# A change to a kernel

A Trainium2 kernel in Tile. Each change is traced through the code before it is run; then its result is given, and at the end why.

## The inputs

From the reference program:

~~~python
D_MODEL = 1024
BATCH = 1
SEQ = 2048
DEPTH = 1
MIX_WIDTH = D_MODEL
ATTN_HEAD_DIM = 64
ATTN_WIDTH = MIX_WIDTH // 2
ATTN_HEADS = ATTN_WIDTH // ATTN_HEAD_DIM
ATTN_KV_HEADS = ATTN_HEADS // 4
ATTN_KV_WIDTH = ATTN_KV_HEADS * ATTN_HEAD_DIM
WINDOW = 128
ATTN_BLOCK = 128
HGRN_KEY_DIM = 128
HGRN_WIDTH = MIX_WIDTH - ATTN_WIDTH
HGRN_HEADS = HGRN_WIDTH // HGRN_KEY_DIM
HGRN_VAL_DIM = HGRN_WIDTH // HGRN_HEADS
HGRN_KEY_WIDTH = HGRN_HEADS * HGRN_KEY_DIM
CHUNK = 64
IN_SPLITS = (ATTN_WIDTH, ATTN_KV_WIDTH, ATTN_KV_WIDTH, HGRN_KEY_WIDTH, HGRN_KEY_WIDTH, HGRN_WIDTH, HGRN_WIDTH)
IN_COLS = sum(IN_SPLITS)
IN_OFFSETS = tuple(int(s) for s in np.cumsum(IN_SPLITS)[:-1])
D_FF = ((8 * D_MODEL) // 3 + 255) // 256 * 256
CONV_WIDTH = 3
N_MOD = 6
EPS = 1e-6
kernel_name = "hymba_style_swa_sink_hgrn2_convffn_adaln"
_drawn_inputs = setup_inputs
def setup_inputs(seed: int = 0) -> dict:
    key = jax.random.key(seed)
    ks = jax.random.split(key, 18)
    f32 = jnp.float32
    def normal(k, shape, scale):
        return jax.random.normal(k, shape, f32) * scale
    def gain(k, shape):
        return 1.0 + 0.05 * jax.random.normal(k, shape, f32)
    return {
        "x": normal(ks[0], (BATCH, SEQ, D_MODEL), 1.0),
        "c": normal(ks[1], (BATCH, D_MODEL), 1.0),
        "ada_w": normal(ks[2], (DEPTH, D_MODEL, N_MOD * D_MODEL), 0.5 * D_MODEL ** -0.5),
        "ada_b": normal(ks[3], (DEPTH, N_MOD * D_MODEL), 0.02),
        "mix_norm_g": gain(ks[4], (DEPTH, D_MODEL)),
        "w_in": normal(ks[5], (DEPTH, D_MODEL, IN_COLS), D_MODEL ** -0.5),
        "b_in": normal(ks[6], (DEPTH, IN_COLS), 0.02),
        "attn_sinks": normal(ks[7], (DEPTH, ATTN_HEADS), 0.5),
        "attn_out_g": gain(ks[8], (DEPTH, ATTN_WIDTH)),
        "hgrn_lb_logits": normal(ks[9], (DEPTH + 1, HGRN_KEY_WIDTH), 0.5),
        "hgrn_out_g": gain(ks[10], (DEPTH, HGRN_WIDTH)),
        "w_out": normal(ks[11], (DEPTH, MIX_WIDTH, D_MODEL), MIX_WIDTH ** -0.5),
        "ffn_norm_g": gain(ks[12], (DEPTH, D_MODEL)),
        "w_up": normal(ks[13], (DEPTH, D_MODEL, 2 * D_FF), D_MODEL ** -0.5),
        "conv_w": normal(ks[14], (DEPTH, CONV_WIDTH, D_FF), CONV_WIDTH ** -0.5),
        "conv_b": normal(ks[15], (DEPTH, D_FF), 0.02),
        "w_down": normal(ks[16], (DEPTH, D_FF, D_MODEL), D_FF ** -0.5),
        "final_norm_g": gain(ks[17], (D_MODEL,)),
    }
def setup_inputs(seed=0):
    import zlib
    import numpy as np
    out = dict(_drawn_inputs(seed))
    spreads = {}
    factors = {'mix_norm_g': 4.266,
     'b_in': 4.078,
     'attn_sinks': 200.0,
     'attn_out_g': 25.741,
     'hgrn_lb_logits': 8.0,
     'hgrn_out_g': 7.74,
     'ffn_norm_g': 4.108,
     'conv_b': 26.143}
    for name, (base, spread) in spreads.items():
        noise = np.random.default_rng([zlib.crc32(name.encode()), seed]).standard_normal(out[name].shape)
        drawn = base * np.exp(spread * noise) if base else spread * noise
        out[name] = __import__('jax').numpy.asarray(drawn.astype(out[name].dtype))
    for name, factor in factors.items():
        out[name] = (out[name] * factor).astype(out[name].dtype)
    return out
~~~

## The kernel

This version passes the check below. Parts that the changes do not touch are left out, as marked.

~~~python
from contextlib import ExitStack
import concourse.bass as bass
import concourse.tile as tile
from concourse import mybir
from concourse.masks import make_identity
from concourse._compat import with_exitstack
F32 = mybir.dt.float32
F32R = mybir.dt.float32r
I32 = mybir.dt.int32
U32 = mybir.dt.uint32
AF = mybir.ActivationFunctionType
ALU = mybir.AluOpType
AX = mybir.AxisListType
PSUM = bass.MemoryType.PSUM
DRAM = bass.MemoryType.DRAM
P = 128
D = 1024
KT = D // P
KH = KT // 2
T = 2048
NB = T // P
EPS = 1e-6
GT = 512
NG = T // GT
BPG = GT // P
# ... lines 26 to 31 stand in the diff
        self.tc, self.engine, self.pinned = tc, engine, pinned
    def __getattr__(self, name):
        fn = getattr(self.engine, name)
        def call(*args, **kwargs):
            ins = fn(*args, **kwargs)
            if self.pinned[0]:
                self.tc.keep_in_program_order(ins)
            return ins
        return call
@with_exitstack
def kernel_body(ctx, tc, x, c, ada_w, ada_b, mix_norm_g, w_in, b_in, attn_sinks, attn_out_g,
                             hgrn_lb_logits, hgrn_out_g, w_out, ffn_norm_g, w_up, conv_w, conv_b, w_down,
                             final_norm_g, out):
    nc = tc.nc
    pinned = [False]
    V, S, G, TE, SY = (InOrder(tc, e, pinned) for e in (nc.vector, nc.scalar, nc.gpsimd, nc.tensor, nc.sync))
    x_v, out_v = x[0], out[0]
    ada_v = ada_w[0].rearrange("(k p) n -> p k n", p=P)
    win_v = w_in[0].rearrange("(k p) n -> p k n", p=P)
    wout_v = w_out[0].rearrange("(k p) n -> p k n", p=P)
    wup_v = w_up[0].rearrange("(k p) n -> p k n", p=P)
    wdn_v = w_down[0]
    const = ctx.enter_context(tc.tile_pool(name="const", bufs=1))
    dram = ctx.enter_context(tc.tile_pool(name="dram", bufs=1, space=DRAM))
    psp = ctx.enter_context(tc.tile_pool(name="psp", bufs=1, space=PSUM))
# ... lines 57 to 63 stand in the diff
        return psp.tile([P, 512], F32, tag=tag, bufs=BANKS[tag], name=name)
    turn = [0]
# ... lines 66 to 72 stand in the diff
        return wp.tile(shape, F32, tag="wraw", bufs=4, name=f"{nm}r")
    ident = const.tile([P, P], F32, name="ident")
    make_identity(nc, ident)
    ones = const.tile([P, 2], F32, name="ones")
    V.memset(ones, 1.0)
    S.activation(ones[:, 1:2], ones[:, 0:1], AF.Sigmoid)
    mhalf = const.tile([P, 8], F32, name="mhalf")
    V.memset(mhalf, -0.5)
    cols = const.tile([P, 208], F32, name="cols")
    names = {}
    def load_rows(eng, dst, specs, base):
        r = 0
        for nm, src, n, view in specs:
            d = dst[r:r + n, :]
            if view is not None:
                d = d.rearrange("r (g e) -> r g e", g=2)
            eng.dma_start(out=d, in_=src)
# ... lines 90 to 94 left out
    def col(nm, i=0, n=1):
        o = names[nm] + i
        return cols[:, o:o + n]
    modc = const.tile([P, 48], F32, name="modc")
    abm = const.tile([P, 4, KT], F32, name="abm")
    def mod_sums(eng, raw, ns, times=True):
        if times:
            eng.tensor_tensor(out=raw, in0=raw, in1=cond.unsqueeze(2).broadcast_to([P, KT, P]), op=ALU.mult)
        for n in ns:
            eng.tensor_tensor(out=raw[:, 0:n, :], in0=raw[:, 0:n, :], in1=raw[:, n:2 * n, :], op=ALU.add)
    def mod_col(ps, raw, n, by=None):
        for k in range(n):
            TE.matmul(ps, lhsT=raw[:, k, :], rhs=ones[:, 0:1] if by is None else by[:, k:k + 1], start=k == 0,
                      stop=k == n - 1)
    def mod_ab(slot, gname, shift0, scale0, k0, n):
        ks_ = slice(k0, k0 + n)
        V.scalar_tensor_tensor(out=abm[:, slot, ks_], in0=modc[:, scale0 + k0:scale0 + k0 + n], scalar=1.0,
                               in1=col(gname, k0, n), op0=ALU.add, op1=ALU.mult)
        V.tensor_copy(out=abm[:, slot + 1, ks_], in_=modc[:, shift0 + k0:shift0 + k0 + n])
    def rstd_of(pool, ss, n, width, nm):
        v = pool.tile([P, n], F32, tag="rs_v", bufs=4, name=f"rv_{nm}")
        G.tensor_scalar(out=v, in0=ss, scalar1=1.0 / width, scalar2=EPS, op0=ALU.mult, op1=ALU.add)
        r = pool.tile([P, n], F32, tag="rs_r", bufs=4, name=f"rr_{nm}")
        G.tensor_tensor(out=r, in0=v, in1=mhalf[:, 0:n], op=ALU.pow)
        return r
    def split(src, hi, lo, hi_eng=None, lo_eng=None):
        if hi_eng is V:
            V.tensor_copy(out=hi, in_=src)
        else:
            S.activation(hi, src, AF.Copy)
        (lo_eng or V).tensor_tensor(out=lo, in0=src, in1=hi.bitcast(F32), op=ALU.subtract)
    def norm_rows(pool, xt, nm, tag, bufs):
        ss = pool.tile([P, 2], F32, tag="ss", bufs=4, name=f"ss_{nm}")
        for i in range(2):
            junk = pool.tile([P, 512], F32, tag=tag, bufs=bufs, name=f"junk_{nm}_{i}")
            S.activation(junk, xt[i], AF.Square, accum_out=ss[:, i:i + 1])
        V.tensor_tensor(out=ss[:, 0:1], in0=ss[:, 0:1], in1=ss[:, 1:2], op=ALU.add)
        return rstd_of(pool, ss[:, 0:1], 1, D, nm)
    def modulate_k(pool, xn, slot, k, hhi, hlo, nm, tag, bufs, ps, hi_eng=None):
# ... lines 134 to 136 left out
        S.activation(hf, ps, AF.Identity, scale=abm[:, slot, k:k + 1], bias=abm[:, slot + 1, k:k + 1])
        split(hf, hhi[:, k, :], hlo[:, k, :], hi_eng)
    def mm3(ps, lh, ll, rh, rl, first, last):
        TE.matmul(ps, lhsT=lh, rhs=rh, start=first, stop=False)
        TE.matmul(ps, lhsT=lh, rhs=rl, start=False, stop=False)
        TE.matmul(ps, lhsT=ll, rhs=rh, start=False, stop=last)
# ... lines 143 to 145 left out
    def load_wout(pool, nh, kh):
        w = t_block(pool, 3 + 2 * nh + kh, f"wo{nh}{kh}")
        for q in range(2):
            k0 = kh * KH + 2 * q
# ... lines 150 to 153 left out
    with ExitStack() as mx:
# ... lines 155 to 157 left out
        su = setup.enter_context(tc.tile_pool(name="su", bufs=1))
# ... lines 159 to 161 left out
        SY.dma_start(out=rc, in_=rows_of(c[0]))
# ... lines 163 to 171 left out
        V.tensor_tensor(out=cond, in0=psC[:, 0:KT], in1=cond, op=ALU.mult)
        xs, xi = [], [None]
        ada0 = {}
        def load_x(b):
# ... lines 176 to 184 left out
            hs = [mt.tile([P, 512], F32, tag="q", bufs=4, name=f"x_{b}_{i}") for i in range(2)]
# ... lines 186 to 199 left out
        V.tensor_copy(out=cols[:, 0:nA], in_=psA[:, 0:nA])
        abg = su.tile([P, KT], F32, name="abg")
        V.scalar_tensor_tensor(out=abg, in0=col("ada_b", KT, KT), scalar=1.0, in1=col("mix_g", 0, KT), op0=ALU.add,
                               op1=ALU.mult)
# ... lines 204 to 228 left out
        def load_wq(pp, nm):
            ws = [w_tiles([P, KT, P], f"{nm}_{jj}") for jj in range(2)]
            for q in range(2):
# ... lines 232 to 236 left out
                for jj in range(2):
                    wh, wl = (t[:, kq, :].rearrange("p k (g e) -> p k g e", g=2) for t in ws[jj])
                    split(r[:, :, :, jj * 64:(jj + 1) * 64], wh, wl)
            return ws
        units = []
        for g in range(NG):
            def add(key, fn, a):
                units.append(((g,) + key, fn, a, f"w{g}_" + "_".join(str(e) for e in key)))
# ... lines 245 to 259 left out
        index = {u[0]: n for n, u in enumerate(units)}
# ... lines 261 to 270 left out
        for i in range(4):
            w0r.append(w_raw([P, KT, P], f"w0_{i}"))
            w0.append((su.tile([P, KT, P], F32R, name=f"w0h_{i}"), su.tile([P, KT, P], F32R, name=f"w0l_{i}")))
# ... lines 274 to 388 left out
        SY.dma_start(out=sink, in_=attn_sinks[0].partition_broadcast(P))
        nsink = m1.tile([P, 8], F32, name="nsink")
        V.tensor_scalar(out=nsink, in0=sink, scalar1=-1.0, scalar2=None, op0=ALU.mult)
        bi_bc = m1.tile([P, 512], F32, name="bi_bc")
        SY.dma_start(out=bi_bc, in_=b_in[0, 1792:2304].partition_broadcast(P))
        ip = su.tile([P, P], I32, name="ip")
        G.iota(ip, pattern=[[0, P]], base=0, channel_multiplier=1)
        it = su.tile([P, P], I32, name="it")
        G.iota(it, pattern=[[1, P]], base=0, channel_multiplier=0)
        ix = su.tile([P, P], I32, name="ix")
        V.tensor_tensor(out=ix, in0=ip, in1=it, op=ALU.bitwise_xor)
        fx = su.tile([P, P], F32, name="fx")
        V.tensor_copy(out=fx, in_=ix)
        fp = su.tile([P, P], F32, name="fp")
        V.tensor_copy(out=fp, in_=ip)
        ft = su.tile([P, P], F32, name="ft")
        V.tensor_copy(out=ft, in_=it)
        mc_q = m1.tile([P, P], U32, name="mc_q")
        V.tensor_tensor(out=mc_q, in0=ft, in1=fp, op=ALU.is_le)
        mc_s = m1.tile([P, P], F32, name="mc_s")
        V.tensor_tensor(out=mc_s, in0=fp, in1=ft, op=ALU.is_le)
        mp_s = m1.tile([P, P], F32, name="mp_s")
        V.tensor_tensor(out=mp_s, in0=fp, in1=ft, op=ALU.is_gt)
        up_s = su.tile([P, P], F32, name="up_s")
        V.tensor_tensor(out=up_s, in0=ft, in1=fp, op=ALU.is_gt)
# ... lines 414 to 417 left out
        V.tensor_single_scalar(out=ix, in_=ip, scalar=1, op=ALU.bitwise_and)
        V.tensor_copy(out=odd, in_=ix)
        V.tensor_scalar(out=even, in0=odd, scalar1=-1.0, scalar2=1.0, op0=ALU.mult, op1=ALU.add)
# ... lines 421 to 435 left out
        V.tensor_copy(out=diag, in_=ident)
        ones_r = m1.tile([P, P], F32R, name="ones_r")
        V.tensor_copy(out=ones_r, in_=ones[:, 0:1].broadcast_to([P, P]))
# ... lines 439 to 441 left out
        mt2 = mx.enter_context(tc.tile_pool(name="mt2", bufs=2, reuse_waits="tile"))
        qa = mx.enter_context(tc.tile_pool(name="qa", bufs=1, reuse_waits="tile"))
# ... lines 444 to 448 left out
        mt = hgp.enter_context(tc.tile_pool(name="mt", bufs=2, side="right", reuse_waits="tile"))
# ... lines 450 to 460 left out
        def mod_end():
            for k in range(KT):
                mod_ab(2, "ffn_g", 24, 32, k, 1)
            gp = bank("gates_t", "tp")
# ... lines 465 to 470 left out
        for g in range(NG):
            hhi, hlo = hh
            def after():
                if defer:
                    t = defer.pop(0)
                    if t % 4 == 0:
                        mod_cols()
                        part.append((t, mt2.tile([P, 4, P], F32, tag="part", bufs=1, name=f"part_{t}")))
                    raw = mt.tile([P, KT, P], F32, tag="ada", bufs=1, name=f"ada_{t}")
# ... lines 480 to 492 left out
            def proj_i():
                i_tok = mt.tile([P, BPG, 512], F32, tag="i_tok", bufs=1, name=f"itok_{g}")
                for pp in range(2):
                    ws = weights(g, "i", pp)
                    for bp in range(2):
                        ps = bank(f"ps_i{g}_{pp}_{bp}", "mm").rearrange("p (a b) -> p a b", a=2)
                        for bb in range(2):
                            b = 2 * bp + bb
                            bs = slice(b * P, (b + 1) * P)
                            for k in range(KT):
                                wh, wl = (t[:, k % 4, :] for t in ws[k // 4])
# ... lines 504 to 508 left out
            def proj_attn():
# ... lines 510 to 521 left out
                for pp in range(2):
                    ws = weights(g, "qp", pp)
                    for jj in range(2):
                        j = 2 * pp + jj
                        ps = proj(ws[jj], f"ps_q{g}_{j}")
                        lo = qa.tile([P, GT], F32R, tag="ql", bufs=2, name=f"ql_{g}_{j}")
# ... lines 528 to 545 left out
            def attention(qT, v_tok):
                st_, cm, osbs = {}, {}, {}
                def scores(u):
                    b, kvg = divmod(u, 2)
                    gb = g * BPG + b
                    bs = slice(b * P, (b + 1) * P)
# ... lines 552 to 569 left out
                    hs = slice(kvg * 4, kvg * 4 + 4)
# ... lines 571 to 573 left out
                    for j in range(4):
                        S.activation(comb[:, j, :], comb[:, j, :], AF.Exp, bias=st[:, 1, j:j + 1], scale=0.125,
                                     accum_out=st[:, 3, j:j + 1])
# ... lines 577 to 580 left out
                def values(u):
# ... lines 582 to 584 left out
                    hs = slice(kvg * 4, kvg * 4 + 4)
# ... lines 586 to 605 left out
                def finish(b):
                    gb = g * BPG + b
                    osf = osbs[b].rearrange("p h e -> p (h e)")
                    mo = mt2.tile([P, 4, P], F32, tag="mo", name=f"mo_{gb}")
                    ss = mt2.tile([P, 1], F32, tag="ss", bufs=4, name=f"ssa_{gb}")
                    S.activation(mo.rearrange("p a b -> p (a b)"), osf, AF.Square, accum_out=ss)
                    r = rstd_of(mt2, ss, 1, 512, f"a{gb}")
                    V.tensor_scalar(out=osf, in0=osf, scalar1=r, scalar2=None, op0=ALU.mult)
                    pst = bank(f"att_t{gb}", "at")
                    for k in range(4):
                        TE.transpose(pst[:, k * P:(k + 1) * P], osf[:, k * P:(k + 1) * P], ident)
                    V.tensor_tensor(out=mo, in0=pst.rearrange("p (a b) -> p a b", a=4),
                                    in1=col("ag", 0, 4).unsqueeze(2).broadcast_to([P, 4, P]), op=ALU.mult)
                    SY.dma_start(out=mix_d[g][:, b, 0:4, :], in_=mo)
# ... lines 620 to 648 left out
            def hg_scores(hs_):
# ... lines 650 to 658 left out
                def sums(h, hi, lo, label):
# ... lines 660 to 665 left out
                for h in hs_:
# ... lines 667 to 672 left out
                    raw = mt.tile([P, GT], F32, tag="ln", bufs=3, name=f"raw0_{g}_{h}")
# ... lines 674 to 677 left out
                    raw = mt.tile([P, GT], F32, tag="ln", bufs=3, name=f"raw1_{g}_{h}")[:, 0:GT // 2]
                    V.tensor_tensor(out=raw, in0=q2[:, :, 1], in1=k2[:, :, 0], op=ALU.mult)
                    split(raw, p1[h][:, 0, :], p1[h][:, 1, :], lo_eng=G)
                def scaled(h, w):
# ... lines 682 to 684 left out
                    ns = GT // (2 * w)
# ... lines 686 to 692 left out
                for h in hs_:
# ... lines 694 to 696 left out
                    raw = mt.tile([P, GT], F32, tag="ln", bufs=3, name=f"raw2_{g}_{h}")
# ... lines 698 to 705 left out
                while w <= 64:
                    for h in hs_:
                        q, k, at = qs[h], ks[h], ats[h]
# ... lines 709 to 744 left out
            def hg_state(hs_):
                st_in = {}
                for h in hs_:
                    nm = f"{g}_{h}"
                    hc = slice(h * P, (h + 1) * P)
                    ups = bank(f"U_{nm}", "hg").rearrange("p (a b) -> p a b", a=4)
# ... lines 751 to 755 left out
                    for cc in range(4):
                        dst = car if cc == 3 else mid[:, cc, :]
                        if st_in[h][cc] is None:
                            V.tensor_copy(out=dst, in_=ups[:, cc, :])
                        else:
                            V.scalar_tensor_tensor(out=dst, in0=st_in[h][cc], scalar=tots[h][:, cc:cc + 1],
                                                   in1=ups[:, cc, :], op0=ALU.mult, op1=ALU.add)
                    scar[h] = car
                for h in hs_:
                    nm = f"{g}_{h}"
                    hc = slice(h * P, (h + 1) * P)
                    ops = bank(f"ho_{nm}", "hg").rearrange("p (a b) -> p a b", a=4)
                    for cc in range(4):
                        cs = slice(cc * P, (cc + 1) * P)
                        s_in = st_in[h][cc]
                        TE.matmul(ops[:, cc, :], lhsT=ats[h][:, cc, :], rhs=i_tok[:, cc, hc], start=True,
                                  stop=s_in is None)
                        if s_in is not None:
                            TE.matmul(ops[:, cc, :], lhsT=qs[h][:, cs], rhs=s_in, start=False, stop=True)
                    on[h] = mt2.tile([P, 4, P], F32, tag="on", bufs=4, name=f"on_{nm}")
                    S.activation(on[h], ops, AF.Square)
                    ss = mt.tile([P, 4], F32, tag="ss4", bufs=4, name=f"ssh_{nm}")
                    V.tensor_reduce(out=ss, in_=on[h], axis=AX.X, op=ALU.add)
                    r = rstd_of(mt, ss, 4, P, f"h{nm}")
                    V.tensor_tensor(out=on[h], in0=ops, in1=r.unsqueeze(2).broadcast_to([P, 4, P]), op=ALU.mult)
            def hg_out(h, ps):
                nm = f"{g}_{h}"
                gt = gate_mul(mt2, ps, col("b_in", 18 + h), "gt", 2, f"g{nm}")
                pst = bank(f"otp_{nm}", "tp")
                for cc in range(4):
                    TE.transpose(pst[:, cc * P:(cc + 1) * P], on[h][:, cc, :], ident)
                V.scalar_tensor_tensor(out=gt, in0=pst, scalar=col("hg", h), in1=gt, op0=ALU.mult, op1=ALU.mult)
                SY.dma_start(out=mix_d[g][:, :, 4 + h, :], in_=gt.rearrange("p (b t) -> p b t", b=BPG))
# ... lines 789 to 799 left out
            weights(g, "i", 0, ahead=1)
            hg_scores((0, 1))
            i_tok = proj_i()
            hg_state((0, 1))
            for h in range(2, 4):
                proj_h(hg_q, h, "hq")
                after()
                proj_h(hg_f, h, "hf")
                after()
            weights(g, "k", 0)
            hg_scores((2, 3))
            hg_state((2, 3))
            if g + 1 < NG:
# ... lines 813 to 819 stand in the diff
            weights(g, "hg", 0)
            attention(*qkv)
            for h in range(4):
                proj_h(hg_out, h, "hg")
                if g + 1 < NG:
                    norm_x(xs[h], (g + 1) * BPG + h)
                after()
                if g + 1 == NG and h == 1:
                    wo = [[load_wout(tb, 0, kh) for kh in range(2)]]
            if g + 1 < NG:
                hh = new_h(f"{g + 1}")
# ... lines 831 to 843 stand in the diff
        turn[0] += 1
        return bank(name, ring[turn[0] % len(ring)])
    def w4(name, dt=F32, n=D):
        return wk.tile([P, n], dt, tag="w4", bufs=6, name=name)
    def w2(name):
        return wk.tile([P, GT], F32, tag="w2", bufs=2, name=name)
    def s_tile(nm):
        return sp.tile([P, 2, KH * P], F32, tag="s", name=nm)
    def flat(t):
        return t.rearrange("p k t -> p (k t)")
    def load_gate(i):
        t = gp_.tile([P, D], F32, tag="gate", name=f"gate{i}")
        SY.dma_start(out=t, in_=mod_f[i * D:(i + 1) * D].partition_broadcast(P))
        return t
    def load_mix(b):
        r = w_raw([P, KT, P], f"mr{b}")
        SY.dma_start(out=r, in_=mix_d[b // BPG][:, b % BPG, :, :])
        a = w_tiles([P, KT, P], f"m{b}")
        split(r, a[0], a[1])
        xt = w4(f"x1_{b}")
        SY.dma_start(out=xt, in_=x_v[b * P:(b + 1) * P, :])
        return a, xt
    def norm_block(b, xt):
        r = norm_rows(wk, [xt[:, i * 512:(i + 1) * 512] for i in range(2)], f"f{b}", "w2", 2)
        xn = w4(f"xn{b}")
        V.tensor_scalar(out=xn, in0=xt, scalar1=r, scalar2=None, op0=ALU.mult)
        return b, xn
    def turn_block(b, xn):
        hf = w4(f"hf{b}")
        for i in range(2):
            ps = acc(f"tpg{b}_{i}")
            for kk in range(KH):
                k = i * KH + kk
                TE.transpose(ps[:, kk * P:(kk + 1) * P], xn[:, k * P:(k + 1) * P], ident)
            for kk in range(KH):
                k = i * KH + kk
                S.activation(hf[:, k * P:(k + 1) * P], ps[:, kk * P:(kk + 1) * P], AF.Identity,
                             scale=abm[:, 2, k:k + 1], bias=abm[:, 3, k:k + 1])
        t0 = (b % 8) * P
        SY.dma_start(out=h2_d[b // 8][:, :, t0:t0 + P], in_=hf.rearrange("p (k t) -> p k t", k=KT))
    T_OF = {"B11": 0, "B21": 1, "T2": 2, "T3": 3, "T1": 4, "T4": 5, "B22": 6}
    tops = {}
    def new_t(hf_, keys):
        for key in keys:
            i = T_OF[key]
            tops[key] = t_block(t_pool(i), i, f"t{hf_}_{key}")
    def build_t(hf_, k, early, late, eng=G, lo_eng=V):
        rl = w_raw([P, 2, GT], f"tl{hf_}_{k}")
        SY.dma_start(out=rl, in_=h2_d[hf_][:, k, :].rearrange("p (c t) -> p c t", c=2))
        rh = w_raw([P, 2, GT], f"th{hf_}_{k}")
        SY.dma_start(out=rh, in_=h2_d[hf_][:, KH + k, :].rearrange("p (c t) -> p c t", c=2))
        tt = s_tile(f"tt{hf_}_{k}")
        def put(key, src):
            split(src, tops[key][0][:, k, :], tops[key][1][:, k, :], lo_eng=lo_eng)
        eng.tensor_tensor(out=tt[:, 0, :], in0=rl[:, 1, :], in1=rl[:, 0, :], op=ALU.subtract)
        eng.tensor_tensor(out=tt[:, 1, :], in0=rh[:, 1, :], in1=tt[:, 0, :], op=ALU.subtract)
        if early:
            put("B11", rl[:, 0, :])
            put("B21", rh[:, 0, :])
            put("T2", tt[:, 1, :])
        if late:
            eng.tensor_tensor(out=rl[:, 1, :], in0=rh[:, 1, :], in1=rl[:, 1, :], op=ALU.subtract)
            put("T3", rl[:, 1, :])
            put("T1", tt[:, 0, :])
            eng.tensor_tensor(out=tt[:, 1, :], in0=rh[:, 0, :], in1=tt[:, 1, :], op=ALU.subtract)
            put("T4", tt[:, 1, :])
            put("B22", rh[:, 1, :])
    halo = gp_.tile([P, NFF, 2], F32, name="halo")
    V.memset(halo, 0.0)
    def prep_up(hf_, ff):
        return prep_up_sums(*prep_up_raw(hf_, ff))
    def prep_up_raw(hf_, ff):
        nm = f"{hf_}_{ff}"
        raw = []
        for which in range(2):
            r = w_raw([P, KT, P], f"wu{nm}_{which}")
            c0 = which * FF + ff * P
            SY.dma_start(out=r, in_=wup_v[:, :, c0:c0 + P])
            raw.append(r)
        ru, rv = (flat(r).rearrange("p (a n) -> p a n", a=2) for r in raw)
        wu = w_tiles([P, KT, P], f"wus{nm}")
        split(raw[0], wu[0], wu[1])
        st = s_tile(f"s{nm}")
        G.tensor_tensor(out=st[:, 0, :], in0=rv[:, 0, :], in1=rv[:, 1, :], op=ALU.add)
        G.tensor_tensor(out=rv[:, 0, :], in0=ru[:, 0, :], in1=rv[:, 0, :], op=ALU.subtract)
        G.tensor_tensor(out=st[:, 1, :], in0=st[:, 0, :], in1=ru[:, 0, :], op=ALU.subtract)
        wv = w_tiles([P, KT, P], f"wvs{nm}")
        split(raw[1], wv[0], wv[1])
        return nm, ru, st, wu, wv
    def prep_up_sums(nm, ru, st, wu, wv):
        ws = (sp.tile([P, KT, P], F32R, tag="sh", name=f"ws{nm}h"), sp.tile([P, KT, P], F32R, tag="sl", name=f"ws{nm}l"))
        split(st, flat(ws[0]).rearrange("p (a n) -> p a n", a=2), flat(ws[1]).rearrange("p (a n) -> p a n", a=2))
        G.tensor_tensor(out=st[:, 1, :], in0=ru[:, 1, :], in1=st[:, 1, :], op=ALU.subtract)
        w4_ = (sp.tile([P, KH, P], F32R, tag="s4h", name=f"w4{nm}h"), sp.tile([P, KH, P], F32R, tag="s4l", name=f"w4{nm}l"))
        split(st[:, 1, :], flat(w4_[0]), flat(w4_[1]))
        def part(w, i):
            return tuple(t[:, i * KH:(i + 1) * KH, :] for t in w)
        return {"A11": part(wu, 0), "A12": part(wu, 1), "S3": part(wv, 0), "A22": part(wv, 1), "S1": part(ws, 0),
                "S2": part(ws, 1), "S4": w4_}
    PRODUCTS = {1: ("A11", "B11"), 2: ("A12", "B21"), 3: ("S4", "B22"), 4: ("A22", "T4"), 5: ("S1", "T1"),
                6: ("S2", "T2"), 7: ("S3", "T3")}
    def up(hf_, ff, ws, order):
        nm = f"{hf_}_{ff}"
        ub = w4(f"ub{nm}", n=2 + HT)
        vv = w4(f"v{nm}").rearrange("p (c t) -> p c t", c=2)
        u2 = w2(f"u2{nm}")
        uc = ub[:, 2:2 + HT].rearrange("p (c t) -> p c t", c=2)
        V.tensor_copy(out=ub[:, 0:2], in_=halo[:, ff, :])
        def add(dst, ps, other):
            V.tensor_tensor(out=dst, in0=ps, in1=other, op=ALU.add)
        sums = [("s1", (1,), lambda d: S.activation(u2, d[1], AF.Copy)),
                ("c11", ("s1", 2), lambda d: add(uc[:, 0, :], d[2], u2)),
                ("u2", ("c11", 6), lambda d: add(u2, d[6], u2)),
                ("u3", ("u2", 7), lambda d: add(vv[:, 0, :], d[7], u2)),
                ("c22", ("u3", 5), lambda d: add(vv[:, 1, :], d[5], vv[:, 0, :])),
                ("u4", ("u3", 5), lambda d: add(u2, d[5], u2)),
                ("c21", ("c22", 4), lambda d: add(vv[:, 0, :], d[4], vv[:, 0, :])),
                ("c12", ("u4", 3), lambda d: add(uc[:, 1, :], d[3], u2))]
        done = {}
        for pr in order:
            a, b = PRODUCTS[pr]
            (wh, wl), (th, tl) = ws[a], tops[b]
            ps = acc(f"ps_u{nm}_{pr}")
            for k in range(KH):
                mm3(ps, wh[:, k, :], wl[:, k, :], th[:, k, :], tl[:, k, :], k == 0, k == KH - 1)
            done[pr] = ps
            for key, needs, fn in sums:
                if key not in done and all(n in done for n in needs):
                    fn(done)
                    done[key] = True
        V.tensor_copy(out=halo[:, ff, :], in_=ub[:, HT:HT + 2])
        cc = w4(f"cc{nm}")
        S.activation(cc, ub[:, 2:2 + HT], AF.Identity, scale=col("cw", 2 * NFF + ff), bias=col("cb", ff))
        V.scalar_tensor_tensor(out=cc, in0=ub[:, 1:1 + HT], scalar=col("cw", NFF + ff), in1=cc, op0=ALU.mult,
                               op1=ALU.add)
# ... lines 979 to 1043 stand in the diff
        ps = acc(f"ps_o{b}_{nh}")
        for k in range(KT):
            wh, wl = (t[:, k % KH, :] for t in wo[nh][k // KH])
            mm3(ps, ah[:, k, :], al[:, k, :], wh, wl, k == 0, k == KT - 1)
        ns = slice(nh * 512, (nh + 1) * 512)
        t = w2(f"ot{b}_{nh}")
        V.tensor_tensor(out=t, in0=ps, in1=gate[:, ns], op=ALU.mult)
        V.tensor_tensor(out=xt[:, ns], in0=t, in1=xt[:, ns], op=ALU.add)
    for b in range(NB):
        if b + 2 < NB:
            mixes.append(load_mix(b + 2))
        if b == 0:
            for b_ in range(2):
                out_mm(b_, 0)
        for nh in range(0 if b > 1 else 1, 2):
            out_mm(b, nh)
        xt = mixes[b][1]
        SY.dma_start(out=x1_d[b], in_=xt)
        prev, pend = pend, norm_block(b, xt)
        if prev is not None:
            turn_block(*prev)
        if b == 9:
            new_t(0, ("B11", "B21", "T2"))
        if 10 <= b < 14:
            build_t(0, b - 10, True, False)
    new_t(0, ("T3", "T1", "T4", "B22"))
# ... lines 1070 to 1133 stand in the diff
def kernel(**inputs):
    import numpy as _np
    import concourse.bacc as _bacc
    import concourse.tile as _tile
    from concourse import mybir as _mybir
    from concourse.bass_utils import run_bass_kernel_spmd as _run
    nc = _bacc.Bacc("TRN2", target_bir_lowering=False, num_devices=1)
    arrays, args = {}, []
    for name in _INS:
        a = _np.ascontiguousarray(inputs[name])
        arrays[f"in_{name}_dram"] = a
        args.append(nc.dram_tensor(f"in_{name}_dram", a.shape, _mybir.dt.from_np(a.dtype), kind="ExternalInput").ap())
    for i, (shape, dtype) in enumerate(_OUTS):
        dt = _mybir.dt.from_np(_np.dtype(dtype))
        args.append(nc.dram_tensor(f"out_{i}_dram", shape, dt, kind="ExternalOutput").ap())
# ... lines 1149 to 1151 left out
    got = tuple(r.results[0][f"out_{i}_dram"] for i in range(len(_OUTS)))
    return got[0]
~~~

## The check

Each version is built for the chip and then run in the instruction-level simulator with its race detector on. The run must end, and the outputs must be finite and agree with the reference within bounds. A version can fail by a data race, a semaphore race, a deadlock, NaN or inf, wrong values, a read of memory that it has not written, or a refusal by the build. The simulator fills memory that was never written with NaN and refuses most reads of bytes that still belong to an earlier tile. Tile gives a tile its slot at its first write; tiles of one tag take their slots in the order in which the code first writes them, while other ready work may be reordered; a deadlock over slots is found when the kernel is built.

## Change 1, to the kernel above

~~~diff
--- before.py
+++ after.py
@@ -26,6 +26,7 @@
 HT = 1024
 FF = 2816
 NFF = FF // P
+NJ = NFF // 2
 NEG = -1.0e30
 class InOrder:
     def __init__(self, tc, engine, pinned):
@@ -57,7 +58,10 @@
     mix_d = [dram.tile([P, BPG, KT, P], F32, name=f"mix_d{i}") for i in range(NG)]
     x1_d = [dram.tile([P, D], F32, name=f"x1_d{i}") for i in range(NB)]
     h2_d = [dram.tile([P, KT, HT], F32, name=f"h2_d{i}") for i in range(T // HT)]
-    act_d = [[dram.tile([P, HT], F32, name=f"act_d{i}_{ff}") for ff in range(NFF)] for i in range(T // HT)]
+    t_d = {key: dram.tile([P, KH, GT], F32, name=f"t_d{key}") for key in ("T1", "T2", "T3", "T4")}
+    act_d = [[dram.tile([P, 2, HT], F32, name=f"act_d{i}_{j}") for j in range(NJ)] for i in range(T // HT)]
+    wc_d = [[dram.tile([P, 4, 256], F32, name=f"wc_d{i}_{j}") for j in range(NJ)] for i in range(2)]
+    xf_d = [dram.tile([P, 2, 512], F32, name=f"xf_d{i}") for i in range(NB // 2)]
     mod_d = dram.tile([16, P], F32, name="mod_d")
     BANKS = {"mm": 3, "hg": 2, "at": 2, "tp": 1}
     def bank(name, tag):
@@ -66,7 +70,8 @@
     def spare(name, tags=("hg", "hg", "at", "at")):
         turn[0] += 1
         return bank(name, tags[turn[0] % len(tags)])
-    wp = ctx.enter_context(tc.tile_pool(name="wp", bufs=3))
+    early, late = ExitStack(), ExitStack()
+    wp = early.enter_context(tc.tile_pool(name="wp", bufs=3))
     def w_tiles(shape, nm):
         return (wp.tile(shape, F32R, tag="whi", name=f"{nm}h"), wp.tile(shape, F32R, tag="wlo", name=f"{nm}l"))
     def w_raw(shape, nm):
@@ -813,7 +818,7 @@
                 xs = [load_x((g + 1) * BPG + b) for b in range(BPG)]
             if g + 1 == NG:
                 hgp.close()
-                tb = ctx.enter_context(tc.tile_pool(name="tb", bufs=1, side="right", reuse_waits="tile"))
+                tb = late.enter_context(tc.tile_pool(name="tb", bufs=1, side="right", reuse_waits="tile"))
             after()
             qkv = proj_attn()
             after()
@@ -831,13 +836,13 @@
                 for k in range(KT):
                     modulate_k(mt, xs, 0, k, hh[0], hh[1], f"h{g + 1}", "ln", 3, spare(f"tp{g + 1}_{k}"), V)
         assert not defer and not part
-    tb2 = ctx.enter_context(tc.tile_pool(name="tb2", bufs=1, reuse_waits="tile"))
-    ta = ctx.enter_context(tc.tile_pool(name="ta", bufs=1, reuse_waits="tile"))
+    tb2 = late.enter_context(tc.tile_pool(name="tb2", bufs=1, reuse_waits="tile"))
+    ta = late.enter_context(tc.tile_pool(name="ta", bufs=1, reuse_waits="tile"))
     def t_pool(i):
         return ta if i < 3 else tb if i < 5 else tb2
-    sp = ctx.enter_context(tc.tile_pool(name="sp", bufs=1, reuse_waits="tile"))
-    gp_ = ctx.enter_context(tc.tile_pool(name="gp", bufs=1, reuse_waits="tile"))
-    wk = ctx.enter_context(tc.tile_pool(name="wk", bufs=1, reuse_waits="tile"))
+    sp = late.enter_context(tc.tile_pool(name="sp", bufs=1, reuse_waits="tile"))
+    gp_ = late.enter_context(tc.tile_pool(name="gp", bufs=1, reuse_waits="tile"))
+    wk = late.enter_context(tc.tile_pool(name="wk", bufs=1, reuse_waits="tile"))
     mod_f = mod_d.rearrange("r e -> (r e)")
     ring = ("mm", "hg", "at", "mm", "hg", "at", "mm")
     def acc(name):
@@ -979,65 +984,47 @@
         V.scalar_tensor_tensor(out=cc, in0=ub[:, 0:HT], scalar=col("cw", ff), in1=cc, op0=ALU.mult, op1=ALU.add)
         S.activation(cc, cc, AF.Silu)
         V.tensor_tensor(out=cc, in0=cc, in1=vv.rearrange("p c t -> p (c t)"), op=ALU.mult)
-        SY.dma_start(out=act_d[hf_][ff], in_=cc)
-    def prep_down(hf_, ch, ff, acts):
-        nm = f"{hf_}_{ch}_{ff}"
-        r = w_raw([P, D], f"wd{nm}")
-        SY.dma_start(out=r, in_=wdn_v[ff * P:(ff + 1) * P, :])
-        w = w_tiles([P, D], f"wds{nm}")
-        if ff % 2 == 0:
-            ra = w4(f"ar{nm}").rearrange("p (i t) -> p i t", i=2)
-            for i in range(2):
-                SY.dma_start(out=ra[:, i, :], in_=act_d[hf_][ff + i][:, ch * GT:(ch + 1) * GT])
-            ah = w4(f"ah{nm}", F32R).rearrange("p (i t) -> p i t", i=2)
-            al = w4(f"al{nm}", F32R).rearrange("p (i t) -> p i t", i=2)
-            split(ra, ah, al)
-            acts[:] = [ah, al]
-        split(r, w[0], w[1])
-        return w, (acts[0][:, ff % 2, :], acts[1][:, ff % 2, :])
-    def down_mm(ps, unit, b4, first, last):
-        (wh, wl), (ah, al) = unit
-        bs = slice(b4 * P, (b4 + 1) * P)
-        for nh in range(2):
-            ns = slice(nh * 512, (nh + 1) * 512)
-            mm3(ps[b4][nh], ah[:, bs], al[:, bs], wh[:, ns], wl[:, ns], first, last)
-    def finish(b, ps, x2, before_up):
-        ts = []
-        for nh in range(2):
-            ts.append(w2(f"t{b}_{nh}"))
-            V.tensor_tensor(out=ts[nh], in0=ps[nh], in1=gate[:, nh * 512:(nh + 1) * 512], op=ALU.mult)
-        ss = wk.tile([P, 2], F32, tag="ss2", bufs=4, name=f"sso{b}")
-        junk = w4(f"junk{b}") if before_up else flat(s_tile(f"junk{b}"))
-        for nh in range(2):
-            ns = slice(nh * 512, (nh + 1) * 512)
-            V.tensor_tensor(out=x2[:, ns], in0=ts[nh], in1=x2[:, ns], op=ALU.add)
-            S.activation(junk[:, ns], x2[:, ns], AF.Square, accum_out=ss[:, nh:nh + 1])
-        V.tensor_tensor(out=ss[:, 0:1], in0=ss[:, 0:1], in1=ss[:, 1:2], op=ALU.add)
-        r = rstd_of(wk, ss[:, 0:1], 1, D, f"o{b}")
-        for nh in range(2):
-            ns = slice(nh * 512, (nh + 1) * 512)
-            V.scalar_tensor_tensor(out=x2[:, ns], in0=x2[:, ns], scalar=r, in1=fin_g[:, ns], op0=ALU.mult,
-                                   op1=ALU.mult)
-            if b == NB - 1:
-                SY.dma_start(out=out_v[b * P:(b + 1) * P, ns], in_=x2[:, ns])
-        if b < NB - 1:
-            SY.dma_start(out=out_v[b * P:(b + 1) * P, :], in_=x2)
-    def load_x2(b, before_up):
-        if b >= NB // 2:
-            i, hl = divmod(b % 8, 2)
-            t = flat(t_pool(i).tile([P, KH, GT], F32, tag=f"T{i}" + "hl"[hl], name=f"x2_{b}"))[:, 0:D]
-        elif b % BPG < 2 or not before_up:
-            t = sp.tile([P, D], F32, tag=("sh", "sl")[b % 2], name=f"x2_{b}")
-        else:
-            t = w4(f"x2_{b}")
-        SY.dma_start(out=t, in_=x1_d[b])
-        return t
+        SY.dma_start(out=act_d[hf_][ff // 2][:, ff % 2, :], in_=cc)
+    def combine_t(k):
+        rl = w_raw([P, 2, GT], f"cl{k}")
+        SY.dma_start(out=rl, in_=h2_d[1][:, k, :].rearrange("p (c t) -> p c t", c=2))
+        rh = w_raw([P, 2, GT], f"ch{k}")
+        SY.dma_start(out=rh, in_=h2_d[1][:, KH + k, :].rearrange("p (c t) -> p c t", c=2))
+        G.tensor_tensor(out=rl[:, 0, :], in0=rl[:, 1, :], in1=rl[:, 0, :], op=ALU.subtract)
+        G.tensor_tensor(out=rl[:, 1, :], in0=rh[:, 1, :], in1=rl[:, 1, :], op=ALU.subtract)
+        G.tensor_tensor(out=rh[:, 1, :], in0=rh[:, 1, :], in1=rl[:, 0, :], op=ALU.subtract)
+        G.tensor_tensor(out=rh[:, 0, :], in0=rh[:, 0, :], in1=rh[:, 1, :], op=ALU.subtract)
+        for key, src in (("T1", rl[:, 0, :]), ("T3", rl[:, 1, :]), ("T2", rh[:, 1, :]), ("T4", rh[:, 0, :])):
+            SY.dma_start(out=t_d[key][:, k, :], in_=src)
+    def reload_t(key):
+        new_t(1, (key,))
+        for i in range(2):
+            r = w_raw([P, 2, GT], f"tr{key}_{i}")
+            ks_ = slice(2 * i, 2 * i + 2)
+            if key in t_d:
+                src = t_d[key][:, ks_, :]
+            else:
+                k0, c = {"B11": (0, 0), "B21": (KH, 0), "B22": (KH, 1)}[key]
+                src = h2_d[1][:, k0 + 2 * i:k0 + 2 * i + 2, c * GT:(c + 1) * GT]
+            SY.dma_start(out=r, in_=src)
+            split(r, tops[key][0][:, ks_, :], tops[key][1][:, ks_, :])
+    def load_wd(r, dh, j):
+        SY.dma_start(out=r, in_=wdn_v[2 * j * P:(2 * j + 2) * P, dh * 512:(dh + 1) * 512]
+                     .rearrange("(i p) n -> p i n", p=P))
+    def combine_w(dh, j):
+        r = w_raw([P, 2, 512], f"cw{dh}_{j}")
+        load_wd(r, dh, j)
+        t = w_raw([P, 4, 256], f"ct{dh}_{j}")
+        b = r.rearrange("p i (c n) -> p (i c) n", c=2)
+        G.tensor_tensor(out=t[:, 0, :], in0=b[:, 3, :], in1=b[:, 1, :], op=ALU.subtract)
+        G.tensor_tensor(out=t[:, 1, :], in0=b[:, 1, :], in1=b[:, 0, :], op=ALU.subtract)
+        G.tensor_tensor(out=t[:, 2, :], in0=b[:, 3, :], in1=t[:, 1, :], op=ALU.subtract)
+        G.tensor_tensor(out=t[:, 3, :], in0=b[:, 2, :], in1=t[:, 2, :], op=ALU.subtract)
+        SY.dma_start(out=wc_d[dh][j], in_=t)
     mixes = [load_mix(0)]
     gate = load_gate(0)
     wo.append([load_wout(tb2, 1, kh) for kh in range(2)])
     mixes.append(load_mix(1))
-    fin_g = gp_.tile([P, D], F32, name="fin_g")
-    SY.dma_start(out=fin_g, in_=final_norm_g.partition_broadcast(P))
     pend = None
     def out_mm(b, nh):
         (ah, al), xt = mixes[b]
@@ -1070,64 +1057,151 @@
     ups = prep_up(0, 0)
     for k in range(KH):
         build_t(0, k, False, True, V)
-    gate = load_gate(1)
     order = (1, 7, 2, 6, 5, 4, 3)
-    orders = {(0, 0): (1, 6, 2, 7, 5, 4, 3), (1, 0): (1, 7, 2, 4, 6, 5, 3)}
+    orders = {(0, 0): (1, 6, 2, 7, 5, 4, 3)}
     for hf_ in range(T // HT):
         for ff in range(NFF):
             cur = ups
             if ff + 1 < NFF:
                 ups = prep_up(hf_, ff + 1)
-            else:
-                acts = []
-                units = [prep_down(hf_, 0, f, acts) for f in range(2)]
+            elif hf_ == 0:
+                ups = prep_up(1, 0)
             up(hf_, ff, cur, orders.get((hf_, ff), order))
             if hf_ == 0 and ff == 0:
                 turn_block(*pend)
-        todo = [(ch, ff) for ch in range(2) for ff in range(NFF)]
-        nxt = 2
-        for ch in range(2):
-            ps = []
-            for b4 in range(BPG):
-                ps.append([acc(f"ps_d{hf_}{ch}{b4}{nh}") if b4 * 2 + nh < 7 else bank(f"ps_d{hf_}{ch}{b4}{nh}", "tp")
-                           for nh in range(2)])
-            tail = 3 if (hf_, ch) == (1, 1) else 2
-            before_up = hf_ == 0 and ch == 1
-            b0 = hf_ * 8 + ch * BPG
-            x2s = [load_x2(b0 + i, before_up) for i in range(BPG)] if hf_ == 1 else []
-            for ff in range(NFF):
-                if ff < NFF - tail:
-                    for b4 in range(BPG):
-                        down_mm(ps, units[ff], b4, ff == 0, False)
-                if nxt < len(todo):
-                    c_, f_ = todo[nxt]
-                    if f_ == 0:
-                        acts, units_n = [], []
-                    u = prep_down(hf_, c_, f_, acts)
-                    (units if c_ == ch else units_n).append(u)
-                    nxt += 1
-                elif hf_ == 0 and ff == NFF - 1:
-                    ups = prep_up_raw(1, 0)
-                if hf_ == 0 and ch == 1 and ff in (2, 6, 10, 14):
-                    if ff == 2:
-                        new_t(1, tuple(T_OF))
-                    build_t(1, (ff - 2) // 4, True, True)
-            if not x2s:
-                x2s = [load_x2(b0 + i, before_up) for i in range(2)]
-            for b4 in range(BPG):
-                for ff in range(NFF - tail, NFF):
-                    down_mm(ps, units[ff], b4, False, ff == NFF - 1)
-                if b0 + b4 == NB - 1:
-                    with tc.high_priority(offset=60):
-                        finish(b0 + b4, ps[b4], x2s[b4], before_up)
-                else:
-                    finish(b0 + b4, ps[b4], x2s[b4], before_up)
-                if len(x2s) < BPG:
-                    x2s.append(load_x2(b0 + b4 + 2, before_up))
-            if ch == 0:
-                units = units_n
-            elif hf_ == 0:
-                ups = prep_up_sums(*ups)
+            if hf_ == 0 and ff in (4, 8, 12, 16):
+                combine_t(ff // 4 - 1)
+            if hf_ == 1 and ff < NFF - 2:
+                for i in range(2 if ff > 17 else 1):
+                    combine_w(*divmod(ff if ff < 18 else 2 * ff + i - 18, NJ))
+        if hf_ == 0:
+            for pr in order:
+                reload_t(PRODUCTS[pr][1])
+    late.close()
+    early.close()
+    dr = ctx.enter_context(tc.tile_pool(name="dr", bufs=1, reuse_waits="tile"))
+    dt_ = ctx.enter_context(tc.tile_pool(name="dt", bufs=1, reuse_waits="tile"))
+    do = ctx.enter_context(tc.tile_pool(name="do", bufs=1, reuse_waits="tile"))
+    ds = [ctx.enter_context(tc.tile_pool(name=f"ds{i}", bufs=1, reuse_waits="tile")) for i in range(2)]
+    sops = {}
+    def s_op(j, hl, name, dt):
+        return ds[0 if j > 8 else 1].tile([P, 7, 256], dt, tag=f"S{j}{hl}", name=name)
+    def build_s(dh, j):
+        nm = f"{dh}_{j}"
+        if j + 1 < NJ:
+            r = s_op(j + 1, "h", f"Sr{nm}", F32)
+            SY.dma_start(out=r[:, 0, :], in_=wdn_v[2 * j * P:(2 * j + 1) * P, dh * 512:dh * 512 + 256])
+            SY.dma_start(out=r[:, 1:3, :], in_=wdn_v[(2 * j + 1) * P:(2 * j + 2) * P, dh * 512:(dh + 1) * 512]
+                         .rearrange("p (c n) -> p c n", c=2))
+            SY.dma_start(out=r[:, 3:7, :], in_=wc_d[dh][j])
+            hi, lo = (s_op(j, hl, f"S{nm}{hl}", F32R) for hl in "hl")
+            split(r, hi, lo)
+        else:
+            hi, lo = (s_op(j, hl, f"S{nm}{hl}", F32R) for hl in "hl")
+            for i in range(7):
+                r = dr.tile([P, 512], F32, tag="raw", bufs=5, name=f"dw{nm}_{i}")[:, 0:256]
+                i_, c = divmod(i + (i > 0), 2)
+                SY.dma_start(out=r, in_=wc_d[dh][j][:, i - 3, :] if i > 2 else
+                             wdn_v[(2 * j + i_) * P:(2 * j + i_ + 1) * P, dh * 512 + c * 256:dh * 512 + (c + 1) * 256])
+                split(r, hi[:, i, :], lo[:, i, :])
+        sops[dh, j] = hi, lo
+    raws, tts, seen = {}, {}, set()
+    DSTEPS = [(dh, tp, j) for dh in range(2) for tp in range(NB // 2) for j in range(NJ)]
+    def load_a(step):
+        dh, tp, j = step
+        nm = f"{dh}_{tp}_{j}"
+        r = dr.tile([P, 4, P], F32, tag="raw", bufs=5, name=f"da{nm}")
+        SY.dma_start(out=r.rearrange("p (i s) t -> p i (s t)", i=2),
+                     in_=act_d[tp // 4][j][:, :, tp % 4 * 256:(tp % 4 + 1) * 256])
+        t = dr.tile([P, 3, P], F32, tag="tmp", bufs=4, name=f"dt{nm}")
+        G.tensor_tensor(out=t[:, 0], in0=r[:, 1], in1=r[:, 3], op=ALU.add)
+        G.tensor_tensor(out=r[:, 1], in0=r[:, 0], in1=r[:, 1], op=ALU.subtract)
+        G.tensor_tensor(out=t[:, 1], in0=t[:, 0], in1=r[:, 0], op=ALU.subtract)
+        G.tensor_tensor(out=t[:, 2], in0=r[:, 2], in1=t[:, 1], op=ALU.subtract)
+        raws[step] = r, t
+    def build_a(step):
+        dh, tp, j = step
+        r, t = raws.pop(step)
+        hi = dt_.tile([P, 7, P], F32R, tag="th", bufs=3, name=f"Th{dh}_{tp}_{j}")
+        lo = dt_.tile([P, 7, P], F32R, tag="tl", bufs=3, name=f"Tl{dh}_{tp}_{j}")
+        split(r, hi[:, 0:4, :], lo[:, 0:4, :])
+        split(t, hi[:, 4:7, :], lo[:, 4:7, :])
+        tts[step] = hi, lo
+    DPROD = {1: (0, 0), 2: (2, 1), 3: (6, 2), 4: (3, 6), 5: (4, 4), 6: (5, 5), 7: (1, 3)}
+    DORDER = (1, 2, 6, 7, 5, 4, 3)
+    ring8 = ("mm", "hg", "at", "mm", "hg", "at", "mm", "tp")
+    ssall = const.tile([P, NB // 2, 2], F32, name="ssall")
+    def d_bank(name):
+        turn[0] += 1
+        return bank(name, ring8[turn[0] % 8])[:, 0:256]
+    def d_unit(dh, tp):
+        nm = f"{dh}_{tp}"
+        ps = {p: d_bank(f"ps_d{nm}_{p}") for p in DORDER}
+        o = do.tile([P, 2, 512], F32, tag="o", name=f"o{nm}")
+        u = do.tile([P, 256], F32, tag="u", name=f"u{nm}")
+        c11, c12, c21, c22 = o[:, 0, 0:256], o[:, 0, 256:], o[:, 1, 0:256], o[:, 1, 256:]
+        def add(dst, p, other):
+            V.tensor_tensor(out=dst, in0=ps[p], in1=other, op=ALU.add)
+        sums = {1: lambda: S.activation(u, ps[1], AF.Copy), 2: lambda: add(c11, 2, u), 6: lambda: add(u, 6, u),
+                7: lambda: add(c21, 7, u), 5: lambda: (add(c22, 5, c21), add(u, 5, u)), 4: lambda: add(c21, 4, c21),
+                3: lambda: add(c12, 3, u)}
+        for j in range(NJ):
+            n = DSTEPS.index((dh, tp, j))
+            for step in DSTEPS[n:n + 3 + 2]:
+                if step not in seen:
+                    seen.add(step)
+                    load_a(step)
+                if step in raws and DSTEPS.index(step) < n + 3:
+                    build_a(step)
+            th, tl = tts.pop((dh, tp, j))
+            sh, sl = sops[dh, j]
+            for p in DORDER:
+                a, b = DPROD[p]
+                mm3(ps[p], th[:, a, :], tl[:, a, :], sh[:, b, :], sl[:, b, :], j == 0, j == NJ - 1)
+                if j == NJ - 1:
+                    sums[p]()
+            yield j
+        xt = do.tile([P, 2, 512], F32, tag="x", name=f"dx{nm}")
+        for i in range(2):
+            SY.dma_start(out=xt[:, i, :], in_=x1_d[2 * tp + i][:, dh * 512:(dh + 1) * 512])
+        V.tensor_tensor(out=o, in0=o, in1=dgate.unsqueeze(1).broadcast_to([P, 2, 512]), op=ALU.mult)
+        V.tensor_tensor(out=o, in0=o, in1=xt, op=ALU.add)
+        ss = ssall[:, tp, :] if dh == 0 else do.tile([P, 2], F32, tag="ss", bufs=2, name=f"ssd{nm}")
+        for i in range(2):
+            S.activation(xt[:, i, :], o[:, i, :], AF.Square, accum_out=ss[:, i:i + 1])
+        if dh:
+            xf = do.tile([P, 2, 512], F32, tag="x", name=f"df{nm}")
+            SY.dma_start(out=xf, in_=xf_d[tp])
+        else:
+            V.tensor_tensor(out=o, in0=o, in1=dfin.unsqueeze(1).broadcast_to([P, 2, 512]), op=ALU.mult)
+            SY.dma_start(out=xf_d[tp], in_=o)
+            return
+        V.tensor_tensor(out=ss, in0=ss, in1=ssall[:, tp, :], op=ALU.add)
+        r = rstd_of(do, ss, 2, D, f"d{nm}")
+        for i in range(2):
+            rows = slice((2 * tp + i) * P, (2 * tp + i + 1) * P)
+            S.activation(xf[:, i, :], xf[:, i, :], AF.Copy, scale=r[:, i:i + 1])
+            SY.dma_start(out=out_v[rows, 0:512], in_=xf[:, i, :])
+            V.scalar_tensor_tensor(out=o[:, i, :], in0=o[:, i, :], scalar=r[:, i:i + 1], in1=dfin, op0=ALU.mult,
+                                   op1=ALU.mult)
+            SY.dma_start(out=out_v[rows, 512:1024], in_=o[:, i, :])
+    for dh in range(2):
+        if dh == 0:
+            for j in range(3):
+                build_s(0, j)
+        for tp in range(NB // 2):
+            for j in d_unit(dh, tp):
+                if tp == 0 and j == 0:
+                    dgate = do.tile([P, 512], F32, tag="gate", name=f"dgate{dh}")
+                    SY.dma_start(out=dgate, in_=mod_f[D + dh * 512:D + (dh + 1) * 512].partition_broadcast(P))
+                    dfin = do.tile([P, 512], F32, tag="fin", name=f"dfin{dh}")
+                    SY.dma_start(out=dfin, in_=final_norm_g[dh * 512:(dh + 1) * 512].partition_broadcast(P))
+                if (dh, tp) == (0, 0) and j + 3 < NJ:
+                    build_s(0, j + 3)
+                if (dh, tp) == (0, NB // 2 - 1) and j > 0:
+                    build_s(1, j - 1)
+                if (dh, tp) == (1, 0) and j == 0:
+                    build_s(1, NJ - 1)
 _INS = ['x', 'c', 'ada_w', 'ada_b', 'mix_norm_g', 'w_in', 'b_in', 'attn_sinks', 'attn_out_g', 'hgrn_lb_logits',
         'hgrn_out_g', 'w_out', 'ffn_norm_g', 'w_up', 'conv_w', 'conv_b', 'w_down', 'final_norm_g']
 _OUTS = [((1, T, D), 'float32')]
~~~

### Trace

1. Diff in order.
   - `NJ = 11`.
   - DRAM: `t_d`, `act_d` in pairs `[P, 2, HT]`, `wc_d`, `xf_d`.
   - `wp` moves into `early`; `tb`, `tb2`, `ta`, `sp`, `gp_`, `wk` move into `late`.
   - The old down projection and `fin_g` go. `combine_t`, `reload_t`, `load_wd` and `combine_w` come in, all through tag `wraw` (4 slots of 4 KiB).
   - The up loop drops `load_gate(1)` and one special order. It gains `prep_up(1, 0)` at ff 21, `combine_t` at ff 4, 8, 12, 16, `combine_w` in half 1, and seven `reload_t` calls.
   - Both stacks close. Pools `dr`, `dt`, `do`, `ds0`, `ds1` open, plus `ssall` in `const`. A seven-product down projection uses all eight PSUM banks in turn.

2. `combine_t(k)`: with rl = (B11, B12) and rh = (B21, B22), the four lines give rl0 = B12-B11, rl1 = B22-B12, rh1 = B22-rl0, rh0 = B21-rh1. `build_t` forms T1 = rl1-rl0, T3 = rh1-rl1, T2 = rh1-T1, T4 = rh0-T2. Each overwrite happens after the last use of the old value: B12 is read for T1 before rl1 changes, and B22 for T3 before rh1 changes. The stores name T1, T3, T2, T4 correctly. Is `h2_d[1]` complete by then? The last `turn_block(*pend)` is at ff 0 and the first `combine_t` at ff 4, so its writers precede it and Tile tracks the DRAM tile.

3. `reload_t`: the order (1, 7, 2, 6, 5, 4, 3) names B11, T3, B21, T2, T1, T4, B22, all seven keys. Two loads of `[P, 2, GT]` cover KH = 4. The new tiles in tags T0..T6 wait for readers in `up(0, 21)`, which is emitted earlier. `tops` is replaced only after that call. Nothing later holds them back.

4. Could `prep_up(1, 0)` before `up(0, 21)` starve? It takes two `wraw`, two of the three `whi`/`wlo` slots and the `sp` tags, as `prep_up(0, 21)` did against `up(0, 20)`. Its `wv` needs the old `wu` released. `up` has seven products and `acc` seven banks, one per product, so the matmuls can finish without that split. No cycle.

5. `combine_w` trips: ff 0..17 give indices 0..17; ff 18 gives 2*18-18 = 18 and 19; ff 19 gives 20 and 21. `divmod(., 11)` covers all 22 pairs once. Values: t0 = B22-B12, t1 = B12-B11, t2 = B22-t1, t3 = B21-t2, i.e. T3, T1, T2, T4.

6. Closing pools: `late` unwinds wk, gp, sp, ta, tb2 on the left and tb on the right, then `early` drops `wp`, which is the top remaining left pool printed. The new pools carry `reuse_waits="tile"`, so first writes wait for old tiles, whose accessors are all emitted. `const`, `psp` and `dram` remain, so `ones`, `mhalf` and the banks stay valid.

7. Space, bytes per partition.
   - S operands: 11*2*7*256*4 = 157,696.
   - `dr`: 5*2048 + 4*1536 = 16,384.
   - `dt`: 2*3*7*128*4 = 21,504.
   - `do`: o 4096, u 1024, x 4096, gate 2048, fin 2048, small tiles at 32 bytes each (2+4+4 of them) 320, together 13,632.
   - Sum 209,216.
   - `const` as printed: ident 512, ones 32, mhalf 32, cols 832, modc 192, abm 128, ssall 64 = 1,792.
   - Total 211,008. The Trainium skill's SBUF page gives 224 KiB less 16 KiB of descriptor scratch, about 212,992. Some 1,800 bytes remain.
   
   Other `const` tiles may stand in omitted lines; it fits unless they are large. `ssall` also adds 64 bytes to the earlier phases, whose totals cannot be formed.

8. Left operand algebra: act pair j holds ff tiles 2j and 2j+1; r = (A11, A21, A12, A22) by (i s). Lines: t0 = A21+A22 = S1; r1 = A11-A21 = S3, after A21 was read; t1 = S1-A11 = S2; t2 = A12-S2 = S4. Slots: 0 A11, 1 S3, 2 A12, 3 A22, 4 S1, 5 S2, 6 S4. Right operand: 0 B11, 1 B21, 2 B22, 3 T3, 4 T1, 5 T2, 6 T4. `DPROD` gives A11B11, A12B21, S4B22, A22T4, S1T1, S2T2, S3T3, as in the up projection.

9. `sums` in order 1, 2, 6, 7, 5, 4, 3: u = P1; c11 = P2+u; u = P1+P6; c21 = u+P7; c22 = P5+c21, u += P5; c21 += P4; c12 = P3+u. These match `up`. T4 = B21-T2, so the plus sign on P4 is right. Each addition has one PSUM input and one SBUF input, within the rule of the Trainium skill's PSUM page.

10. `build_s` staging: `build_s(0, 2)` loads into S3h, splits to S2, then `build_s(0, 3)` writes S3h after the staging tile's readers. First-write order in tag S3h is staging, then operand, as coded. j = 10 uses seven `raw` tiles; i = 0, 1, 2 give (i_, c) = (0,0), (1,0), (1,1), correct. For dh 1, `build_s(1, j-1)` follows the yield of j in unit (0, 7). Its staging slot S_j and target S_{j-1} are both past their last emitted matmuls. `build_s(1, 9)` at j 10 takes S10h after the j 10 matmuls. `build_s(1, 10)` comes at (1, 0) j 0, before its use at j 10. In (0, 0), S_{j+3} is built ahead of step j+3.

11. Slot cycle in `dr`/`dt`? At step n loads reach n+4 and builds n+2. Step 0: three builds, five loads; `tmp` has 4 slots, and the fifth waits only on build 0, already emitted. `th` holds n, n+1, n+2; tile n+2 replaces n-1, whose matmuls precede. With `build_s(., 10)` two raws are outstanding out of five, so seven one-use tiles pass through three or more slots, each split at once. For (1, 10) the split waits for S10 readers of unit (0, 7), emitted earlier. No cycle.

12. PSUM: `ring8` gives seven of eight tags per unit; any eight consecutive turns use mm 3, hg 2, at 2, tp 1, matching `BANKS`. Allocation and first-write order both follow `DORDER`. Each product has its own bank with start at j 0, so no `first_mm` clears another group. Reads come after the last j.

13. Epilogue: `dgate`/`dfin` are set at the j 0 yield and used after the last yield. `mod_f[D:2D]` is what `load_gate(1)` read. `xt` is loaded, added into o, then overwritten by squares; `xf` takes tag "x" after those accesses. At dh 0 the squares read o before the multiply by `dfin`, and `xf_d` gets x2*g. At dh 1 ss adds both halves, width D, n = 2, and both column halves get r. Both `ssall` columns are written at dh 0 for each tp before the read. Row slices 2*tp+i match s.

14. `S.activation(xf, xf, AF.Copy, scale=r[:, i:i+1])` is a new form: Copy with a pointer scale. The Trainium skill's ScalarE page says an ACTIVATE's scale may be a per-partition pointer, whichever table is read; Copy gets its own operand handling, so a builder objection is not fully excluded. G operations touch SBUF only.

15. No fault emerges. The riskiest new access is the staging of raw weights in the next operand's slot, closed by `build_s(1, j - 1)` being emitted after the matmuls of j. Residual risk is the narrow space sum and the Copy scale. The forecast is that the version passes.

Verdict before the run: it passes the check (chance of passing: 80 in 100).

### Result

The version passed the check.

## Why change 1 passed

A near version deadlocked:

~~~text
DeadlockException: Deadlock detected!
Tile da0_0_5_16879 (needed by I-16880, InstDMACopy from kernel.py::37) is waiting for a slot of tag 'raw' of pool 'dr' (bufs=4); all of that tag's slots are held by da0_0_1_16863, da0_0_3_16871, dt0_0_1_16866, dt0_0_3_16874.
Tile dx0_1_17690 (needed by I-17691, InstDMACopy from kernel.py::37) is waiting for a slot of tag 'x' of pool 'do' (bufs=1); all of that tag's slots are held by dx0_0_17320.
Tile Sr1_0_19585 (needed by I-19586, InstDMACopy from kernel.py::37) is waiting for a slot of tag 'S1h' of pool 'ds1' (bufs=1); all of that tag's slots are held by S0_1h_16842.
[cut]
~~~

From that version to this one (the hunks that bear on the fault; 2 others are left out):

~~~diff
--- before.py
+++ after.py
@@ -1084,6 +1084,4 @@
     do = ctx.enter_context(tc.tile_pool(name="do", bufs=1, reuse_waits="tile"))
     ds = [ctx.enter_context(tc.tile_pool(name=f"ds{i}", bufs=1, reuse_waits="tile")) for i in range(2)]
-    def d_raw(shape, nm):
-        return dr.tile(shape, F32, tag="raw", bufs=4, name=nm)
     sops = {}
     def s_op(j, hl, name, dt):
@@ -1100,34 +1098,28 @@
             split(r, hi, lo)
         else:
-            r = d_raw([P, 2, 512], f"dw{nm}")
-            load_wd(r, dh, j)
-            t = d_raw([P, 4, 256], f"dc{nm}")
-            SY.dma_start(out=t, in_=wc_d[dh][j])
             hi, lo = (s_op(j, hl, f"S{nm}{hl}", F32R) for hl in "hl")
-            split(r[:, 0, 0:256], hi[:, 0, :], lo[:, 0, :])
-            split(r[:, 1, :].rearrange("p (c n) -> p c n", c=2), hi[:, 1:3, :], lo[:, 1:3, :])
-            split(t, hi[:, 3:7, :], lo[:, 3:7, :])
+            for i in range(7):
+                r = dr.tile([P, 512], F32, tag="raw", bufs=5, name=f"dw{nm}_{i}")[:, 0:256]
+                i_, c = divmod(i + (i > 0), 2)
+                SY.dma_start(out=r, in_=wc_d[dh][j][:, i - 3, :] if i > 2 else
+                             wdn_v[(2 * j + i_) * P:(2 * j + i_ + 1) * P, dh * 512 + c * 256:dh * 512 + (c + 1) * 256])
+                split(r, hi[:, i, :], lo[:, i, :])
         sops[dh, j] = hi, lo
     raws, tts, seen = {}, {}, set()
     DSTEPS = [(dh, tp, j) for dh in range(2) for tp in range(NB // 2) for j in range(NJ)]
-    def load_a(dh, tp, j0):
-        n = min(2, NJ - j0)
-        r = d_raw([P, 2, 4, P], f"da{dh}_{tp}_{j0}")
-        for i in range(n):
-            SY.dma_start(out=r[:, i].rearrange("p (i s) t -> p i (s t)", i=2),
-                         in_=act_d[tp // 4][j0 + i][:, :, tp % 4 * 256:(tp % 4 + 1) * 256])
-        t = d_raw([P, 2, 3, P], f"dt{dh}_{tp}_{j0}")
-        r_, t_ = r[:, 0:n], t[:, 0:n]
-        G.tensor_tensor(out=t_[:, :, 0], in0=r_[:, :, 1], in1=r_[:, :, 3], op=ALU.add)
-        G.tensor_tensor(out=r_[:, :, 1], in0=r_[:, :, 0], in1=r_[:, :, 1], op=ALU.subtract)
-        G.tensor_tensor(out=t_[:, :, 1], in0=t_[:, :, 0], in1=r_[:, :, 0], op=ALU.subtract)
-        G.tensor_tensor(out=t_[:, :, 2], in0=r_[:, :, 2], in1=t_[:, :, 1], op=ALU.subtract)
-        for i in range(n):
-            seen.add((dh, tp, j0 + i))
-            raws[dh, tp, j0 + i] = r[:, i], t[:, i]
+    def load_a(step):
+        dh, tp, j = step
+        nm = f"{dh}_{tp}_{j}"
+        r = dr.tile([P, 4, P], F32, tag="raw", bufs=5, name=f"da{nm}")
+        SY.dma_start(out=r.rearrange("p (i s) t -> p i (s t)", i=2),
+                     in_=act_d[tp // 4][j][:, :, tp % 4 * 256:(tp % 4 + 1) * 256])
+        t = dr.tile([P, 3, P], F32, tag="tmp", bufs=4, name=f"dt{nm}")
+        G.tensor_tensor(out=t[:, 0], in0=r[:, 1], in1=r[:, 3], op=ALU.add)
+        G.tensor_tensor(out=r[:, 1], in0=r[:, 0], in1=r[:, 1], op=ALU.subtract)
+        G.tensor_tensor(out=t[:, 1], in0=t[:, 0], in1=r[:, 0], op=ALU.subtract)
+        G.tensor_tensor(out=t[:, 2], in0=r[:, 2], in1=t[:, 1], op=ALU.subtract)
+        raws[step] = r, t
     def build_a(step):
         dh, tp, j = step
-        if step not in seen:
-            load_a(dh, tp, j)
         r, t = raws.pop(step)
         hi = dt_.tile([P, 7, P], F32R, tag="th", bufs=3, name=f"Th{dh}_{tp}_{j}")
@@ -1156,9 +1148,9 @@
         for j in range(NJ):
             n = DSTEPS.index((dh, tp, j))
-            for step in DSTEPS[n + 1:n + 6]:
+            for step in DSTEPS[n:n + 3 + 2]:
                 if step not in seen:
-                    load_a(*step)
-            for step in DSTEPS[n:n + 3]:
-                if step not in tts and (step[0], step[2]) in sops:
+                    seen.add(step)
+                    load_a(step)
+                if step in raws and DSTEPS.index(step) < n + 3:
                     build_a(step)
             th, tl = tts.pop((dh, tp, j))
~~~

The easiest place to break is the lookahead through tag `raw`, since a load that runs ahead of the builds needs slots only those builds free. In this version the loop over `DSTEPS[n:n + 3 + 2]` starts at the current step and calls `load_a(step)` then `build_a(step)` in turn. On the first trip, loads 0, 1 and 2 are each followed by their split, and only loads 3 and 4 stay outstanding. That uses two of five `raw` slots, and `tmp` has its own four.

The near version ran the lookahead loads first, over `DSTEPS[n + 1:n + 6]`, in pairs that took two `raw` slots each. `da0_0_1`, `dt0_0_1`, `da0_0_3` and `dt0_0_3` filled all four, as the message says, and `da0_0_5` had no slot. Step 0 was loaded last, inside `build_a`, so `da0_0_0` stood behind `da0_0_5` in the tag's order. `Th0_0_0` needed `da0_0_0`, and the split of step 2, which frees `da0_0_1` (step 1's entry in `raws` is replaced by `da0_0_0`), came after it in tag `th`.

The deciding rule is the checker's: tiles of one tag are first written in code order. The holders come from the message, the order from the code. The waits on `dx0_1` and `Sr1_0` belong to later steps and likely only follow.

On a chip. No chip run of this version is shown, and a pass in the simulator leaves that open.

The trace in hindsight. The forecast was right. Step 11 decided it: loads to n+4, builds to n+2, two raws outstanding out of five, three `th` slots for n to n+2. Step 10 closes the S slots as well. The sums recount: 209,216 plus 1,792 is 211,008, leaving about 1,800 of about 212,800. The result settles, for the checker, the two residual doubts of steps 7 and 14: the space and `AF.Copy` with a pointer scale both build. Step 6's pool order and step 7's `const` total rested partly on left-out lines. Step 15 named the staging slots as riskiest; the near run stuck first on `raw`, which step 11 had already closed.

To carry over. To be checked in a software-pipelined load loop: list the first trip's tiles per tag in code order and check that, whenever all of a tag's slots are held, the releasing reader of at least one of them does not sit behind a later tile of that same tag that still waits for a slot, the current step's own load included.
